# A change to a kernel

A Trainium2 kernel in raw Bass. Each change is traced through the code before it is run; then its result is given, and at the end why.

## The inputs

From the reference program:

~~~python
D_MODEL = 1024
BATCH = 1
SEQ = 512
DEPTH = 1
CHUNK = 64
CONV_CH = D_MODEL
CONV_WIDTH = 31
SG_WIDTH = D_MODEL
SG_HEADS = 8
SG_HEAD_DIM = SG_WIDTH // SG_HEADS
SG_BLOCK = 128
N_GROUPS = 4
EXPERTS_PER_GROUP = 8
N_EXPERTS = N_GROUPS * EXPERTS_PER_GROUP
TOP_K = 2
D_EXPERT = D_MODEL // 2
EXPERT_BLOCK = 256
IN_COLS = 2 * CONV_CH + 2 * SG_WIDTH + 2 * D_MODEL
EPS = 1e-6
N_HEADS_A = 8
HEAD_DIM_A = 64
N_IDX_HEADS = 16
IDX_DIM = 64
TOPK_MAX = 256
N_HEADS_B = 8
QK_NOPE_DIM = 64
QK_ROPE_DIM = 32
V_DIM_B = 64
Q_LORA = 384
KV_LORA = 256
D_MIX = N_HEADS_A * HEAD_DIM_A + N_HEADS_B * V_DIM_B
D_FF = 2816
ROPE_THETA = 10000.0
Q_BLOCK = 128
PROJ_SIZES = (
    N_HEADS_A * HEAD_DIM_A,
    HEAD_DIM_A,
    HEAD_DIM_A,
    N_IDX_HEADS * IDX_DIM,
    IDX_DIM,
    N_IDX_HEADS,
    Q_LORA,
    KV_LORA,
    QK_ROPE_DIM,
)
D_PROJ = sum(PROJ_SIZES)
_drawn_inputs = setup_inputs
def setup_inputs(seed=0):
    out = dict(first_inputs(seed))
    for name, value in second_inputs(seed + 1).items():
        if name != "x":
            out[name + "_2"] = value
    return out
def setup_inputs(seed=0):
    import zlib
    import numpy as np
    out = dict(_drawn_inputs(seed))
    spreads = {}
    factors = {'conv_ln_g': 2.897,
     'sg_ln_g': 3.708,
     'sg_ln_b': 3.307,
     'b_sg': 4.55,
     'b_router_group': 3.818,
     'b_router_expert': 4.312,
     'g_q_lat_2': 5.801,
     'g_kv_lat_2': 3.269,
     'g_ffn2_2': 3.158}
    for name, (base, spread) in spreads.items():
        noise = np.random.default_rng([zlib.crc32(name.encode()), seed]).standard_normal(out[name].shape)
        drawn = base * np.exp(spread * noise) if base else spread * noise
        out[name] = __import__('jax').numpy.asarray(drawn.astype(out[name].dtype))
    for name, factor in factors.items():
        out[name] = (out[name] * factor).astype(out[name].dtype)
    return out
~~~

## The kernel

This version passes the check below. Parts that the changes do not touch are left out, as marked.

~~~python
from contextlib import ExitStack
import numpy as np
import concourse.bass as bass
from concourse import mybir
P = 128
T = 512
TT = T // P
D = 1024
KT = D // P
EPS = 1e-6
CONV_W = 31
PAD = CONV_W - 1
HEADS_SG = 8
DVE_CONV = 6
N_OWN = D // P - DVE_CONV
SG_CHUNK = 64
GROUPS, PER_GROUP = 4, 8
EXPERTS = GROUPS * PER_GROUP
D_EXP = 512
TOP = 2
CAP, CAP_BITS = 64, 6
PASSES = (TOP * T) // CAP + EXPERTS
FF = 2816
FT = FF // P
HALF = D // 2
HALF_T = T // 2
BIG = 1.0e5
NEG = -1.0e30
FAR = -3.0e38
MARK = -3.3e38
AWAY = 99.0
HA, HDA, HI, HB = 8, 64, 16, 8
NOPE, ROPE, VB = 64, 32, 64
QL, KVL = 384, 256
C_QA, C_KA, C_VA, C_QI = 0, 512, 576, 640
C_KI, C_WI, C_CQ, C_CKV, C_KR = 1664, 1728, 1744, 2128, 2384
NARROW = 384
TOPK = 128
RAW, SPLIT = 4, 2
WSLOTS = 3
CK, CN = 2, 512
F32 = mybir.dt.float32
F32R = mybir.dt.float32r
I32 = mybir.dt.int32
ALU = mybir.AluOpType
ACT = mybir.ActivationFunctionType
AX = mybir.AxisListType
C_IN, G_IN, N_IN = 0, 0, 12
C_SGO, G_SGO = 48, 12
C_CVO, G_CVO = 56, 14
C_WO, G_WO = 64, 16
C_UP = [72, 186]
G_UP = [18, 38]
N_UP = 11
C_DN = [116, 230]
G_DN = [29, 49]
C_MIX, G_MIX, N_MIX = 158, 31, 5
C_MO, G_MO = 178, 36
PRODUCTS = ("A11B11", "S3T3", "A12B21", "S2T2", "A22T4", "S1T1", "S4B22")
QUARTERS = {0: (0, 0), 2: (1, 0), 6: (1, 1)}
TERM_OF = {1: 0, 3: 1, 4: 2, 5: 3}
# ... lines 62 to 67 stand in the diff
K_CB = 640
K_IOTA = 1152
K_TOK = 1216
K_HALF = 1220
K_CA = 1224
K_SA, K_CBT, K_SB = K_CA + T, K_CA + 2 * T, K_CA + 3 * T
K_N = K_CA + 4 * T
K_Q = K_N
K_I2 = K_Q + P + 2 * T
K_ALL = K_I2 + T
def constants():
    c = np.zeros((P, K_ALL), np.float32)
    p = np.arange(P)
    c[:, K_ID:K_ID + P] = np.eye(P)
    c[:, K_ONE:K_ONE + P] = 1
    c[:, K_UP:K_UP + P] = p[:, None] < p[None, :]
    def rotation(starts, half):
        m = np.zeros((P, P), np.float32)
        for s in starts:
            for j in range(half):
                m[s + half + j, s + j] = -1
                m[s + j, s + half + j] = 1
        return m
    c[:, K_RA:K_RA + P] = rotation((0, HDA), HDA // 2)
    c[:, K_RB:K_RB + P] = rotation((NOPE,), ROPE // 2)
    c[:, K_CB + 384:K_CB + 512] = np.where(p[None, :] <= p[:, None], 0, NEG)
    c[:, K_IOTA:K_IOTA + 64] = np.arange(64)
    c[:, K_TOK:K_TOK + TT] = p[:, None] + P * np.arange(TT)
    c[:, K_HALF] = p // CAP
    def angles(dim):
        inv = np.float32(10000.0) ** (-np.arange(0, dim, 2, dtype=np.float32) / np.float32(dim))
        return np.arange(T, dtype=np.float32)[None, :] * inv.astype(np.float32)[:, None]
    a = angles(HDA)[p % (HDA // 2)]
    c[:, K_CA:K_CA + T], c[:, K_SA:K_SA + T] = np.cos(a), np.sin(a)
    b = angles(ROPE)[p % (ROPE // 2)]
    rope = ((p >= NOPE) & (p < NOPE + ROPE))[:, None]
    c[:, K_CBT:K_CBT + T] = np.where(rope, np.cos(b), 1)
    c[:, K_SB:K_SB + T] = np.where(rope, np.sin(b), 0)
    c[:, K_Q:K_Q + P] = rotation(range(0, P, ROPE), ROPE // 2)
    c[:, K_Q + P:K_Q + P + T], c[:, K_Q + P + T:K_I2] = np.cos(b), np.sin(b)
    c[:, K_I2:K_ALL] = 2 * np.arange(T)
    return c
def program(nc, A, out):
    with ExitStack() as ctx:
        def sb(name, n, dt=F32):
            return ctx.enter_context(nc.sbuf_tensor(name, [P, n], dt))
        def sem(name):
            return ctx.enter_context(nc.semaphore(name))
        NR = GROUPS + EXPERTS
        const = sb("const", K_N)
        vec = sb("vec", 432)
        wr_ = sb("w_router", KT * NR + NR)
        scatter_row = sb("scatter_row", PASSES + 4, I32)
        sched = sb("schedule", 2 * PASSES + 3 + EXPERTS, I32)
        e_int = sb("expert_of_pass", 2 * PASSES, I32)
        mix_gain = sb("mix_gain", 8)
        g_cur = [sb(f"gather_now{b}", 1, I32) for b in range(2)]
        s_cur = [sb(f"scatter_now{b}", 1, I32) for b in range(2)]
        pos_i = sb("slot_of_token", TT * TOP, I32)
        row_gain = sb("gathered_row_gain", 8)
        gather_row = sb("gather_row", PASSES + 4, I32)
        eps_t = sb("eps", 3)
        sb("up_to_a_boundary", 5)
        xT_ = sb("xT", KT * T)
        raw_ = sb("w_raw", RAW * CK * CN)
        with nc.sbuf_tensor("expert_down_third", [P, 2 * SPLIT * CK * CN], F32) as wd3_:
            pass
        whi_ = sb("w_hi", SPLIT * CK * CN, F32R)
        wlo_ = sb("w_lo", SPLIT * CK * CN, F32R)
        stat_mean = sb("stat_mean", T)
        stat_std = sb("stat_std", T)
        eps_col = eps_t[:, 0:1]
        sq_ = sb("sq", 2 * T)
        junk = sb("unused_squares", T)
        def tiles(t, n=T):
            return t[:, :].rearrange("p (k n) -> p k n", n=n)
        xT, sq = tiles(xT_), tiles(sq_)
        raw = raw_[:, :].rearrange("p (s k n) -> p s k n", s=RAW, k=CK)
        whi = whi_[:, :].rearrange("p (s k n) -> p s k n", s=SPLIT, k=CK)
        wlo = wlo_[:, :].rearrange("p (s k n) -> p s k n", s=SPLIT, k=CK)
# ... lines 148 to 172 left out
        with ExitStack() as c1:
# ... lines 174 to 178 left out
            with ExitStack() as c2:
# ... lines 180 to 182 left out
                dx_ = c2.enter_context(nc.sbuf_tensor("down_operands", [P, DSLOTS * 4 * HALF_T], F32R))
# ... lines 184 to 202 left out
        dxh, dxl = (dx_[:, :].rearrange("p (s f k n) -> p s f k n", s=DSLOTS, f=2, k=CK)[:, :, f] for f in range(2))
# ... lines 204 to 251 left out
        w_lo = sem("w_lo_ready")
        w_used = sem("w_used")
# ... lines 254 to 301 left out
        def square(eng, src, gain=1.0):
            if cnt["sq_act"] >= 2:
                eng.wait_ge(sq_u, cnt["sq_act"] - 1)
            eng.activation(sq[:, cnt["sq_act"] % 2, :], src, ACT.Square, scale=gain).then_inc(sq_r, 1)
            cnt["sq_act"] += 1
        def squares(eng, src, tile_wait, n=KT, gain=None):
            for k in range(n):
                tile_wait(k)
                square(eng, src[:, k, :], 1.0 if gain is None else gain[:, k:k + 1])
# ... lines 311 to 328 left out
        def rows_ready(eng, stage, half, t):
            if stage % 2 and half and t != 1:
                eng.wait_ge(x1_r, rows_before(stage, 1) + (1 if t else 2))
            elif stage % 2 or t == TT - 1:
# ... lines 333 to 335 left out
        def turn_half(eng, bt, half, ready=None, ts=range(TT)):
            for t in ts:
                if ready is not None:
# ... lines 339 to 352 left out
        def square_row(eng, out, src, total):
            eng.wait_ge(rsq_r, cnt["rsq"])
            eng.activation(out, src, ACT.Square, accum_out=total).then_inc(rsq_r, 1)
# ... lines 356 to 395 left out
        def load_chunk(eng, c, slot, src, second=None, n2=0):
            if not isinstance(c, int) or c >= RAW:
                eng.wait_ge(w_lo, c - RAW + 1)
            if second is None:
                eng.dma_start(raw[:, slot, :, :], src).then_inc(w_raw[slot], 16)
            else:
                eng.dma_start(raw[:, slot, :, 0:CN // 2], src).then_inc(w_raw[slot], 16)
                eng.dma_start(raw[:, slot, :, CN // 2:CN], second).then_inc(w_raw2[slot], 16)
        def split_hi(eng, c0, k, i=0, step=0, up=None, n=CN):
            slot = (c0 + k) % RAW
            eng.wait_ge(w_raw[slot], 16 * ((c0 + k) // RAW + 1) + i * (16 * step // RAW))
            if up is not None:
                eng.wait_ge(w_raw2[slot], 16 * (up // RAW + 1) + i * (16 * step // RAW))
            if step or c0 + k >= SPLIT:
                eng.wait_ge(w_used, c0 + k - SPLIT + 1 + i * step)
            eng.activation(whi[:, (c0 + k) % SPLIT, :, 0:n], raw[:, slot, :, 0:n], ACT.Copy).then_inc(w_hi, 1)
        def split_lo(eng, c0, k, i=0, step=0, n=CN):
            slot, s = (c0 + k) % RAW, (c0 + k) % SPLIT
            eng.wait_ge(w_hi, c0 + k + 1 + i * step)
            eng.tensor_tensor(wlo[:, s, :, 0:n], raw[:, slot, :, 0:n], whi[:, s, :, 0:n].bitcast(F32),
                              ALU.subtract).then_inc(w_lo, 1)
# ... lines 417 to 420 left out
        def mul_chunk(eng, c0, k, g, kts, xh, xl, first, last, i=0, step=0, ms=range(4)):
            s = (c0 + k) % SPLIT
            eng.wait_ge(w_lo, c0 + k + 1 + i * step)
# ... lines 424 to 428 left out
            mm.then_inc(w_used, 1)
        def mul_group(eng, c0, g, xh, xl, i=0, step=0):
            if step or g >= 2:
                eng.wait_ge(evac[g % 2], seen(g) - 1 + i * (step // 8))
            for k in range(4):
                mul_chunk(eng, c0, k, g, (2 * k, 2 * k + 1), xh, xl, k == 0, k == 3, i, step)
# ... lines 435 to 456 left out
        def stat(o, t=None):
            return small[:, o:o + TT] if t is None else small[:, o + t:o + t + 1]
        def row(name, n):
            src = A[name]
            src = src.rearrange("o h q -> o (h q)") if len(src.shape) == 3 else src
            return src.to_broadcast([P, n])
        def x1_ready(eng, half, t):
            rows_ready(eng, 0, half, t)
        def sp_vectors(sp):
            for name, (o, n) in at.items():
                src = A[name]
                src = src.rearrange("(k p) -> k p", p=P) if len(src.shape) == 1 else \
                    src.rearrange("o (k p) -> (o k) p", p=P)
                sp.dma_start(vec_rows[o % P:o % P + n, o // P, :], src).then_inc(vec_in, 16)
# ... lines 471 to 530 left out
        def mul_rows(eng, c, g, kts, xh, xl, first, last):
            s = c % SPLIT
            eng.wait_ge(w_lo, c + 1)
# ... lines 534 to 542 left out
            mm.then_inc(w_used, 1)
        def pe_block1(pe):
# ... lines 545 to 577 left out
            def turn_rows(src, t):
                b = (4, 6, 0, 2)[t]
                for k in range(KT):
                    mm = pe.transpose(psum[:, b + k // 4, (k % 4) * P:(k % 4 + 1) * P], src[:, k, t * P:(t + 1) * P], ident)
# ... lines 582 to 611 left out
            def first_chunk():
                s = C_IN % SPLIT
                pe.wait_ge(w_lo, C_IN + 1)
# ... lines 615 to 619 left out
                mm.then_inc(w_used, 1)
# ... lines 621 to 691 left out
        def act_block1(act):
            def read_group(g):
                act.wait_ge(w_used, C_IN + 4 * g + 4)
# ... lines 695 to 721 left out
            def square_rows(src, i, mean, sum_):
# ... lines 723 to 725 left out
                act.activation(row_squares, src[:, t, :], ACT.Square, bias=stat(mean, t), accum_out=stat(sum_, t)).then_inc(
# ... lines 727 to 823 left out
        def dve_block1(dve):
# ... lines 825 to 845 left out
            def read_glu(g):
                dve.wait_ge(w_used, C_IN + 4 * g + 4)
# ... lines 848 to 853 left out
            done = [0]
            def convolve(n):
                for i in range(done[0], min(done[0] + n, KT * (CONV_W - 1))):
# ... lines 857 to 866 left out
                done[0] += n
# ... lines 868 to 895 left out
            def read_gated(g, name, gate_):
                dve.wait_ge(w_used, 4 * g + 4)
# ... lines 898 to 972 left out
        def residual_rows(dve, stage, half, used, scale=None, ts=range(TT)):
            g = ROWS_G[stage] + half
            for t in ts:
                if t < TT - 1:
                    dve.wait_ge(row_done, (TT - 1) * (stage + half) + stage // 2 + t + 1)
                else:
                    dve.wait_ge(w_used, used)
                rows = rows_tok[:, t, half * HALF:half * HALF + HALF]
                if scale is None:
# ... lines 982 to 986 left out
        moe = {n: sem("moe_" + n) for n in (
            "h_tok", "h_dram", "routed", "table",
            "tables", "x_t", "x", "gu", "act", "prod", "h_t", "h", "y", "pass", "done", "begun", "sums", "drained", "pair", "prepared", "hot", "spread", "gu_half")}
# ... lines 990 to 1036 left out
        def expert_rows(name, e, k):
            src = A[name].rearrange("o e (h p k) n -> (o e) p h k n", p=P, k=k)
            return src[e] if isinstance(e, int) else src[bass.ds(e, 1)].rearrange("o p h k n -> p (o h) k n")
        def load_gate_up(sp, e, b, hs=(0, 1)):
            for h in hs:
                landed = (w_gu, w_gu2)[h]
                for w, name in enumerate(("w_expert_gate", "w_expert_up")):
                    src = A[name].rearrange("o e (h p k) n -> (o e) h p k n", p=P, k=KT // 2)
                    src = src[e, h] if isinstance(e, int) else src[bass.ds(e, 1), h].rearrange("o p k n -> p (o k) n")
                    sp.dma_start(wgu[b][:, w, h * KT // 2:(h + 1) * KT // 2, :], src).then_inc(landed[b], 16)
# ... lines 1047 to 1057 left out
        def sp_moe(sp):
            sp.wait_ge(w_used, C_WO)
# ... lines 1060 to 1064 left out
            sp.wait_ge(w_used, C_WO + 8)
# ... lines 1066 to 1074 left out
            def end_of(i, b):
                o = S_END + WSLOTS * i + b
                place = sched[0:1, o:o + 1] if isinstance(i, int) else sched[0:1, bass.ds(o, 1)]
# ... lines 1078 to 1095 left out
            sp.wait_ge(moe["done"], 1)
# ... lines 1097 to 1103 left out
        def logits_part(pe, k):
            if k < 4:
                pe.wait_ge(xt_a, k + 1)
            elif k % 2 == 0:
# ... lines 1108 to 1116 left out
        def pe_moe(pe):
# ... lines 1118 to 1141 left out
            def turn(n, b):
                pe.wait_ge(gathered[b], 16 * (n // 2 + 1) if isinstance(n, int) else n * 8 + (16 - 8 * b))
                if not isinstance(n, int) or n >= 2:
# ... lines 1145 to 1148 left out
            def gate_up(n, b, w, halfway, turns):
                for k in range(KT):
                    if k == KT // 2:
                        if halfway is not None:
# ... lines 1153 to 1161 left out
            def down(n, b, w):
# ... lines 1163 to 1168 left out
            def turns_of(n):
                return pe.value_load(sched[0:1, n:n + 1] if isinstance(n, int) else sched[0:1, bass.ds(S_TURN + n, 1)],
                                     min_val=0, max_val=EXPERTS // WSLOTS)
            def slot_of(n):
                return pe.value_load(sched[0:1, S_SLOT + n:S_SLOT + n + 1] if isinstance(n, int)
# ... lines 1174 to 1193 left out
            def second_half(n, b):
                turns, slot = turns_of(n), slot_of(n)
                def down_of(w):
                    pe.wait_ge(w_dn[w], turns * 16 + 16)
                    down(n, b, w)
                pe.wait_ge(moe["h"], n + 1)
                if not isinstance(n, int) or n >= 2:
# ... lines 1201 to 1214 left out
            pe.sem_inc(moe["pass"], 1)
# ... lines 1216 to 1250 left out
        def act_moe(act):
# ... lines 1252 to 1267 left out
            def pass2(n, b):
                act.wait_ge(moe["gu"], n + 2)
                if not isinstance(n, int) or n >= 2:
# ... lines 1271 to 1293 left out
        def dve_moe(dve):
            dve.wait_ge(tables_in, 48)
            dve.tensor_tensor(both_gains, gain_of("norm_final_g"), gain_of("g_ffn1_2"), ALU.mult).then_inc(gain_r, 1)
            dve.wait_ge(w_lo, C_WO + 8)
# ... lines 1298 to 1416 left out
            def weighted(n, b):
                dve.wait_ge(moe["pass"], n + 2)
                if not isinstance(n, int) or n >= 2:
                    dve.wait_ge(scattered[b], (n - b) * 8)
                w = row_weight[:, n:n + 1] if isinstance(n, int) else row_weight[:, bass.ds(n, 1)]
# ... lines 1422 to 1437 left out
            n = last_pair(dve)
            h_in(n, 0)
            product(n + 1, 1)
            dve.sem_inc(moe["drained"], 1)
            for t in range(TT):
                sum_rows(dve, t)
        def sum_rows(dve, t):
            dve.wait_ge(y_in[t], 16)
            dve.tensor_tensor(rows_tok[:, t, :], y_tok[:, t, 0, :], rows_tok[:, t, :], ALU.add).then_inc(moe["pair"], 1)
            dve.wait_ge(moe["pair"], 2 * t + 1)
            dve.tensor_tensor(rows_tok[:, t, :], y_tok[:, t, 1, :], rows_tok[:, t, :], ALU.add).then_inc(moe["pair"], 1)
        def sum_last(dve, t):
            dve.wait_ge(moe["spread"], t + 1)
            dve.wait_ge(moe["pair"], 2 * t + 2)
            b = (4 + 2 * t) % 8
            if t < TT - 1:
                dve.tensor_tensor(rows_tok[:, t, :], psum[:, b:b + 2, :].rearrange("p b n -> p (b n)"), rows_tok[:, t, :],
                                  ALU.add).then_inc(moe["sums"], 1)
                return
            for q in range(2):
                cols = slice(q * T, q * T + T)
                dve.tensor_tensor(rows_tok[:, t, cols], psum[:, b + q, :], rows_tok[:, t, cols], ALU.add).then_inc(
                    moe["sums"], 1)
        def pool_moe(pool):
            pool.wait_ge(lg_u, KT)
            pool.memset(ar1[:, 24576:25600], 0.0).then_inc(idx_r, 1)
            pool.wait_ge(moe["tables"], 1)
            pool.wait_ge(moe["h_dram"], 16 * TT)
            def gather(n, b):
                if not isinstance(n, int) or n >= 2:
                    pool.wait_ge(moe["x_t"], n - 1)
                if isinstance(n, int) and n < 2:
                    now = gather_row[:, n:n + 1]
                    pool.sem_inc(idx_r, 1)
                else:
                    g = gather_row[:, n:n + 1] if isinstance(n, int) else gather_row[:, bass.ds(n, 1)]
                    now = g_cur[b][:, 0:1]
                    pool.tensor_copy(g_cur[b][:, :], g).then_inc(idx_r, 1)
                    pool.wait_ge(idx_r, 4 if isinstance(n, int) and n == 2 else 2 * n - 1)
                pool.sem_inc(moe["begun"], 1)
                pool.indirect_dma_start(xg[b], None, h_dram[:, :], bass.IndirectOffsetOnAxis(ap=now, axis=0),
                                        bounds_check=2 * T - 1, oob_is_err=False).then_inc(gathered[b], 16)
            def scatter(n, b):
                s = scatter_row[:, n:n + 1] if isinstance(n, int) else scatter_row[:, bass.ds(n, 1)]
                if not isinstance(n, int) or n >= 2:
                    pool.wait_ge(scattered[b], (n - b) * 8)
                pool.tensor_copy(s_cur[b][:, :], s).then_inc(idx_r, 1)
                pool.wait_ge(idx_r, 2 * n + 6)
                pool.wait_ge(moe["y"], n + 1)
                pool.sem_inc(moe["begun"], 1)
                pool.indirect_dma_start(y_dram[:, :], bass.IndirectOffsetOnAxis(ap=s_cur[b][:, 0:1], axis=0), y_row[b], None,
                                        bounds_check=2 * TOP * T - 1, oob_is_err=False).then_inc(scattered[b], 16)
            pool.wait_ge(moe["prepared"], 64)
            pool.wait_ge(idx_r, 1)
            gather(0, 0)
            gather(1, 1)
            gather(2, 0)
            pool.wait_ge(moe["tables"], 2)
            def two(i):
                for b in range(2):
                    gather(2 * i + 3 + b, 1 - b)
                    scatter(2 * i + b, b)
            two(0)
            total = pool.value_load(sched[0:1, S_END + EXPERTS - 1:S_END + EXPERTS], min_val=EXPERTS, max_val=PASSES)
            with pool.Fori(1, PASSES // 2) as i:
                with pool.If(i * 2 + 2 < total):
                    two(i)
            n = last_pair(pool)
            for b in range(2):
                pool.wait_ge(scattered[b], n * 8)
                pool.wait_ge(gathered[b], n * 8 + (32 - 16 * b))
            pool.sem_inc(moe["done"], 1)
            pool.wait_ge(moe["prepared"], 80)
            for b in range(2):
                pool.tensor_copy(token_col[:, b:b + 1], gather_row[:, bass.ds(n + b, 1)]).then_inc(idx_r, 1)
                pool.wait_ge(idx_r, 2 * n + 5 + 2 * b)
                pool.sem_inc(moe["begun"], 1)
                pool.tensor_scalar(hot_of[b], junk[:, :], const[:, K_HALF:K_HALF + 1], token_col[:, b:b + 1], ALU.add,
                                   ALU.is_equal).then_inc(idx_r, 1)
            pool.wait_ge(idx_r, 2 * n + 8)
            pool.sem_inc(moe["hot"], 2)
        fgate_r = sem("ffn_gate_ready")
        sums_r = sem("token_sums_ready")
        terms_r = [sem(f"weight_terms_ready{j}") for j in range(2)]
        terms = [[nc.dram_tensor(f"weight_terms{j}{n}", (P, N_UP, CN), F32, kind="Internal").ap() for n in range(4)]
                 for j in range(2)]
        dx_hi = sem("down_operand_hi_ready")
        dx_lo = sem("down_operand_lo_ready")
        first_kept = sem("down_first_product_kept")
        joined = sem("down_sums_joined")
        fscaled_r = sem("ffn_gate_scaled")
        fprod_r = sem("ffn_products_scaled")
        diag = ar3[:, 24576:25088]
        kept = sq_[:, :].rearrange("p (t n) -> p t n", t=2)
        row_junk = ar3[:, 8192:9216]
        over_root = stat_std[:, :].unsqueeze(1).to_broadcast([P, 2, T])
        def pair_size(m):
            return min(CK, N_UP - CK * m)
        def down_weights(j):
            return A[f"w{j + 1}_down_2"].rearrange("o (k e p) n -> p e (o k) n", e=2, p=P)
        def weight_quarter(down, m, e, half):
            return down[:, e, CK * m:CK * m + pair_size(m), half * CN:half * CN + CN]
        def term(j, n, m):
            return terms[j][n][:, CK * m:CK * m + pair_size(m), :]
        def weights_of(down, j, prod, m):
            if prod in QUARTERS:
                return weight_quarter(down, m, *QUARTERS[prod])
            return term(j, TERM_OF[prod], m)
        def raw_of_down(j, x):
            return raw[:, (C_DN[j] + x) % RAW, 0:pair_size(x % N_CH), :]
        def operand_of(x):
            prod, m = x // N_CH, x % N_CH
            ks, first, second = slice(CK * m, CK * m + pair_size(m)), slice(0, HALF_T), slice(HALF_T, T)
            return (act[:, ks, 0, first], act[:, ks, 0, second], act[:, ks, 1, first], s2[:, ks, :],
                    act[:, ks, 1, second], s1[:, ks, :], s4[:, ks, :])[prod]
        def down_slots(x):
            s, n = x % DSLOTS, pair_size(x % N_CH)
            third = hlo_[:, 4 * T:8 * T].rearrange("p (f k n) -> p f k n", f=2, k=CK)
            high, low = (whi[:, s], wlo[:, s]) if s < SPLIT else (third[:, 0], third[:, 1])
            return high[:, 0:n, :], low[:, 0:n, :], dxh[:, s, 0:n, :], dxl[:, s, 0:n, :]
        def sp_ffn(sp, j):
            gate = A[f"w{j + 1}_gate_2"].rearrange("o (k p) n -> p (o k) n", p=P)
            up = A[f"w{j + 1}_up_2"].rearrange("o (k p) n -> p (o k) n", p=P)
            down = A[f"w{j + 1}_down_2"].rearrange("o (k p) n -> p (o k) n", p=P)
            H = CN // 2
            def load_group(g, i=0, ks=range(4)):
                c = (g + 2 * i) * H
                cols = slice(c, c + H) if isinstance(c, int) else bass.ds(c, H)
                for k in ks:
                    load_chunk(sp, C_UP[j] + 4 * g + k + 8 * i, (C_UP[j] + k) % RAW, gate[:, 2 * k:2 * k + 2, cols],
                               up[:, 2 * k:2 * k + 2, cols])
            if j == 0:
                sp.wait_ge(moe["drained"], 1)
                load_group(0, ks=(0,))
                sp.wait_ge(moe["spread"], 1)
                load_group(0, ks=(1,))
                sp.wait_ge(moe["spread"], TT)
                load_group(0, ks=(2, 3))
                load_group(1)
            with sp.Fori(1 - j, N_UP // 2) as i:
                for g in range(2):
                    load_group(g, i)
            load_group(N_UP - 1)
            down = down_weights(j)
            sp.wait_ge(terms_r[j], TERMS)
            for x in range(N_DN):
                prod, m = x // N_CH, x % N_CH
                sp.wait_ge(w_lo, C_DN[j] + x - RAW + 1)
                sp.dma_start(raw[:, (C_DN[j] + x) % RAW, 0:pair_size(m), :], weights_of(down, j, prod, m)).then_inc(
                    w_raw[(C_DN[j] + x) % RAW], 16)
            if j:
                sp.wait_ge(joined, 16)
# ... lines 1590 to 1614 stand in the diff
                k = g + 2 * i
                k = slice(k, k + 1) if isinstance(k, int) else bass.ds(k, 1)
                n = N_SUM_OPS * j + 4 * g + 8 * i
                a11, a12 = act[:, k, 0, 0:HALF_T], act[:, k, 1, 0:HALF_T]
                a21, a22 = act[:, k, 0, HALF_T:T], act[:, k, 1, HALF_T:T]
                pool.tensor_tensor(a21, a11, a21, ALU.subtract).then_inc(sums_r, 1)
                pool.wait_ge(sums_r, n + 1)
                pool.tensor_tensor(s2[:, k, :], a22, a21, ALU.add).then_inc(sums_r, 1)
                pool.wait_ge(sums_r, n + 2)
                pool.tensor_tensor(s4[:, k, :], s2[:, k, :], a12, ALU.subtract).then_inc(sums_r, 1)
                pool.tensor_tensor(s1[:, k, :], s2[:, k, :], a11, ALU.subtract).then_inc(sums_r, 1)
            token_sums(0)
            token_sums(1)
# ... lines 1628 to 1633 stand in the diff
                turn_half(pe, 4, 0, lambda t: pe.wait_ge(moe["sums"], max(t + 1, 2)))
                hold_clock(pe, 0, 2)
                def second_halves(t):
                    pe.wait_ge(lo_r, 4 * KT + 4)
                    pe.wait_ge(moe["sums"], TT + 1)
                first_group(pe, C_UP[j], G_UP[j], 4, second_halves, 3)
            else:
                first_group(pe, C_UP[j], G_UP[j], 6, lambda t: group_read(pe, G_MO + 1), 2)
            mul_groups(pe, C_UP[j] + 4, G_UP[j] + 1, N_UP - 1, hhi, hlo)
            banks = (4, 6, 0, 2, 4, 0, 2)
            group_read(pe, G_DN[j] - 2)
            for x in range(N_DN):
                prod, m = x // N_CH, x % N_CH
                if m == 0:
                    if prod == 2:
                        group_read(pe, G_DN[j] - 1)
                    if prod == 4:
                        pe.wait_ge(first_kept, j + 1)
                        pe.wait_ge(joined, 8 * j + 1)
                    if prod == 5:
                        pe.wait_ge(joined, 8 * j + 4)
                    if prod == 6:
                        pe.wait_ge(joined, 8 * j + 5)
                pe.wait_ge(w_lo, C_DN[j] + x + 1)
                pe.wait_ge(dx_lo, N_DN * j + x + 1)
                w_h, w_l, x_h, x_l = down_slots(x)
                n = pair_size(m)
                order = [(a, t) for t in range(2) for a in range(n)] if m == N_CH - 1 else \
                    [(a, t) for a in range(n) for t in range(2)]
                for a, t in order:
                    f, o = slice(t * P, t * P + P), psum[:, banks[prod] + t, :]
                    begin, end = m == 0 and a == 0, m == N_CH - 1 and a == n - 1
                    pe.matmul(o, x_h[:, a, f], w_h[:, a, :], start=begin, stop=False)
                    pe.matmul(o, x_l[:, a, f], w_h[:, a, :], start=False, stop=False)
                    mm = pe.matmul(o, x_h[:, a, f], w_l[:, a, :], start=False, stop=end)
                    if x == N_DN - 1 and t == 0:
                        mm.then_inc(row_done, 1)
                mm.then_inc(w_used, 1)
                if j == 0 and x == 6 * N_CH + 2:
                    group_read(pe, G_DN[0])
                    turn_half(pe, 4, 0)
        def act_ffn(act, j):
            def gate(g, i=0):
                act.wait_ge(fscaled_r, N_UP * j + g + 1 + 2 * i)
                act.activation(gated[:, g % 2, :, :], gated[:, g % 2, :, :], ACT.Silu).then_inc(fgate_r, 1)
            def group(g, i=0, step=0, ks=range(4)):
                for k in ks:
                    if k == 3 and g:
                        gate(g - 1, i)
                    split_hi(act, C_UP[j] + 4 * g, k, i, step, up=16 + 4 * N_UP * j + 4 * g + k)
            group(0, ks=(0,))
            if j == 0:
                for t in range(TT):
                    if t == TT - 1:
                        act.wait_ge(gain_r, 2)
                        turned_high(act, 4, 4, both_gains, range(4))
                    act.wait_ge(moe["sums"], t + 1 if t < TT - 1 else TT + 1)
                    square_row(act, row_junk, rows_tok[:, t, :], stat(X_SQ, t))
                group(0, ks=(1,))
                act.wait_ge(rsq_r, cnt["rsq"])
                act.activation(stat(X_INV), stat(X_SQ), ACT.Sqrt, bias=eps_col, scale=1.0 / D).then_inc(rroot_r, 1)
                group(0, ks=(2,))
                turned_high(act, 4, 4, both_gains, range(4, KT))
                for t in range(TT):
                    if t == 2:
                        group(0, ks=(3,))
                    act.wait_ge(x3_r, t + 1)
                    square_row(act, row_junk, rows_tok[:, t, :], stat(V_SQ, t))
                act.wait_ge(rsq_r, cnt["rsq"])
                act.activation(stat(V_INV), stat(V_SQ), ACT.Sqrt, bias=eps_col, scale=1.0 / D).then_inc(rroot_r, 1)
            else:
                square_half(act, 2, 1, range(TT - 1))
                group(0, ks=(1,))
                square_half(act, 2, 1, (TT - 1,))
                root_of_halves(act, 5)
                group(0, ks=(2,))
                turned_high(act, 6, 4, gain_of("g_ffn2_2"), range(4, KT))
                group(0, ks=(3,))
            group(1, ks=(0, 1))
            group(1, ks=(2, 3))
# ... lines 1714 to 1717 left out
            for x in range(N_DN):
                prod, m = x // N_CH, x % N_CH
                w_h, _, x_h, _ = down_slots(x)
                r = C_DN[j] + x
                act.wait_ge(w_raw[r % RAW], 16 * (r // RAW + 1))
                act.wait_ge(w_used, C_DN[j] + (x - 1 if x < SPLIT else x - 2 if x >= DSLOTS else 0))
# ... lines 1724 to 1731 left out
                if x == N_CH + 2:
                    act.wait_ge(w_used, C_DN[j] + N_CH)
# ... lines 1734 to 1736 left out
                if j == 0 and x == 6 * N_CH + 4:
                    act.wait_ge(w_lo, C_DN[0] + 6 * N_CH)
                    turned_high(act, 5, 4, gain_of("g_mix_2"), range(4))
        def dve_ffn(dve, j):
            def scaled(g, i=0):
                dve.wait_ge(w_used, C_UP[j] + 4 * g + 4 + 8 * i)
                b = 4 * ((G_UP[j] + g) % 2)
                dve.tensor_tensor(gated[:, g % 2, :, :], psum[:, b:b + 2, :], over_root, ALU.mult).then_inc(fscaled_r, 1)
            def products(g, i=0):
# ... lines 1746 to 1750 left out
                kt = slice(kt, kt + 2) if isinstance(kt, int) else bass.ds(kt, 2)
                dve.tensor_tensor(act_tiles[:, kt, :], gated[:, g % 2, :, :], psum[:, b:b + 2, :],
                                  ALU.mult).then_inc(evac[g % 2], 1)
            def group(g, i=0, step=0):
                for k in range(4):
                    if k == 1 and g == 1 and isinstance(i, int):
                        spread_read(dve, 1 + 2 * j, 4)
                    split_lo(dve, C_UP[j] + 4 * g, k, i, step)
# ... lines 1759 to 1796 left out
            def add_bank(used, b, rows, scale=0.5):
                dve.wait_ge(w_used, C_DN[j] + used)
# ... lines 1799 to 1803 left out
            def after(x):
# ... lines 1805 to 1817 left out
                if x == 4 * N_CH + 2:
                    dve.wait_ge(w_used, C_DN[j] + 4 * N_CH)
# ... lines 1820 to 1840 left out
            def last_rows():
                for t in range(2):
                    if t == 0:
                        dve.wait_ge(row_done, 2 * (TT - 1) * (j + 1) + j + 1)
                    else:
                        dve.wait_ge(w_used, C_DN[j] + N_DN)
# ... lines 1847 to 1849 left out
            for x in range(N_DN):
# ... lines 1851 to 1853 left out
                dve.wait_ge(w_hi, C_DN[j] + x + 1)
                dve.tensor_tensor(w_l, raw_of_down(j, x), w_h.bitcast(F32), ALU.subtract).then_inc(w_lo, 1)
# ... lines 1856 to 1933 left out
        def sp_mix(sp):
            wv = A["w_in_2"].rearrange("o (k p) n -> p (o k) n", p=P)
            def cols(k, dst, src, n, s):
                slot = (C_MIX + k) % RAW
                sp.dma_start(raw[:, slot, :, dst:dst + n], wv[:, 2 * (k % 4):2 * (k % 4) + 2, src:src + n]).then_inc(s, 16)
            with nc.allow_non_contiguous_dma(reason="narrow columns"):
                for k in range(4):
                    sp.wait_ge(w_lo, C_MIX + k - RAW + 1)
                    cols(k, 0, C_KA, 64, w_raw[(C_MIX + k) % RAW])
                    for dst, src, n in ((64, C_KI, 64), (128, C_VA, 64), (192, C_KR, ROPE), (224, C_WI, 2 * HI),
                                        (256, C_CKV, P)):
                        cols(k, dst, src, n, kv_cols[k % 4])
# ... lines 1946 to 1948 left out
            for k in range(12, 16):
                sp.wait_ge(w_lo, C_MIX + k - RAW + 1)
                cols(k, 0, C_CKV + P, P, w_raw[(C_MIX + k) % RAW])
                cols(k, P, C_CQ, QL, kv_cols[k % 4])
            sp.wait_ge(w_used, C_MIX)
# ... lines 1954 to 1967 left out
            for g in range(2):
                for k in range(4):
                    load_chunk(sp, C_MO + 4 * g + k, (C_MO + k) % RAW,
                               wo[:, 2 * MO_K[k]:2 * MO_K[k] + 2, CN * g:CN * g + CN])
                    if g == 1 and k == 1:
                        sp.wait_ge(w_used, C_MIX + 20)
# ... lines 1974 to 2027 left out
        def pe_mix(pe):
            first_group(pe, C_MIX, G_MIX, 5, lambda t: group_read(pe, G_DN[0] + 1), 2, range(3))
            def rotate_rows(rs):
                group_read(pe, G_MIX + rot_group[rs[0]])
                for r in rs:
                    src, kind = ropes[r]
                    pe.matmul(psum[:, rot_bank[r], :], rot_of[kind], src, start=True, stop=True).then_inc(mx["rot"], 1)
# ... lines 2035 to 2119 left out
            for u in range(len(units) + 6):
# ... lines 2121 to 2124 left out
                elif u < len(units) and u % 2 == 0:
# ... lines 2126 to 2238 left out
        def dve_mix(dve):
            dsts = [ar3[:, 2560:4096], ar3[:, 18688:20736], ar3[:, 20736:22784], ar3[:, 4096:6144], ar3[:, 0:2048]]
            def read_group(g):
                dve.wait_ge(w_used, C_MIX + 4 * g + 4)
# ... lines 2243 to 2261 left out
            def rotated(r):
                src = ropes[r][0]
                dve.wait_ge(mx["rot_read"], r + 1)
                dve.wait_ge(mx["cos"], r + 1)
                if r:
                    dve.tensor_tensor(src, cos_at(r), pr[:, r % 3, :], ALU.add).then_inc(mx["rope"], 1)
# ... lines 2268 to 2313 left out
            done = 0
            def choose_to(n):
                nonlocal done
                while done < n:
                    choose(done)
                    done += 1
# ... lines 2320 to 2415 left out
        def pool_mix(pool):
            pool.wait_ge(tables_in, 48)
            pool.wait_ge(w_used, C_MIX)
# ... lines 2419 to 2551 left out
~~~

## The check

Each version is built for the chip and then run in the instruction-level simulator with its race detector on. The run must end, and the outputs must be finite and agree with the reference within bounds. A version can fail by a data race, a semaphore race, a deadlock, NaN or inf, wrong values, a read of memory that it has not written, or a refusal by the build. The simulator fills memory that was never written with NaN and refuses most reads of bytes that still belong to an earlier tile.

## Change 1, to the kernel above

~~~diff
--- before.py
+++ after.py
@@ -62,6 +62,8 @@
 N_CH = (N_UP + 1) // 2
 N_DN = len(PRODUCTS) * N_CH
 DSLOTS, TERMS = 3, 16 * 8 * N_CH
+TERM_STEPS = ((0, (0, 1)), (1, (0, 0)), (2, (1, 0)), (3, (0, 1)), (0, (1, 1)), (3, (0, 0)), (1, 0), (2, 1))
+TERMS_AHEAD, TERMS_FROM = 2, 16
 ROWS_G = (G_WO, G_DN[0], G_MO, G_DN[1])
 TURNED = (19, 32, 39)
 K_ID, K_ONE, K_UP, K_RA, K_RB = 0, 128, 256, 384, 512
@@ -1590,25 +1592,21 @@
                 sp.dma_start(sq_[:, :], A["g_final_2"].rearrange("(o d) -> o d", o=1).to_broadcast([P, D])).then_inc(
                     tables_in, 16)
         N_SUM_OPS = 4 * N_UP
+        def term_step(pool, j, n):
+            step, m = n // N_CH, n % N_CH
+            down = down_weights(j)
+            to, source = TERM_STEPS[step]
+            src = weight_quarter(down, m, *source) if isinstance(source, tuple) else term(j, source, m)
+            if n in (4 * N_CH, 6 * N_CH, 7 * N_CH):
+                pool.wait_ge(terms_r[j], 16 * n)
+            elif n >= TERMS_AHEAD:
+                pool.wait_ge(terms_r[j], 16 * (n - TERMS_AHEAD + 1))
+            pool.dma_start(term(j, to, m), src, accum_op=ALU.add if step >= 4 else ALU.bypass).then_inc(terms_r[j], 16)
         def pool_terms(pool, j):
-            down = down_weights(j)
-            def term_dma(n, src, step=None):
-                for m in range(N_CH):
-                    pool.dma_start(term(j, n, m), src(m), accum_op=ALU.bypass if step is None else ALU.add).then_inc(
-                        terms_r[j], 16)
-            def quarter(e, half):
-                return lambda m: weight_quarter(down, m, e, half)
-            term_dma(0, quarter(0, 1))
-            term_dma(1, quarter(0, 0))
-            term_dma(2, quarter(1, 0))
-            term_dma(3, quarter(0, 1))
-            pool.wait_ge(terms_r[j], 4 * N_CH * 16)
-            term_dma(0, quarter(1, 1), 1)
-            term_dma(3, quarter(0, 0), 1)
-            pool.wait_ge(terms_r[j], 6 * N_CH * 16)
-            term_dma(1, lambda m: term(j, 0, m), 1)
-            pool.wait_ge(terms_r[j], 7 * N_CH * 16)
-            term_dma(2, lambda m: term(j, 1, m), 1)
+            if j == 0:
+                pool.wait_ge(w_used, TERMS_FROM)
+            for n in range(8 * N_CH):
+                term_step(pool, j, n)
         def pool_ffn(pool, j):
             def token_sums(g, i=0):
                 pool.wait_ge(evac[g % 2], seen(G_UP[j] + g) + i)
@@ -1628,6 +1626,7 @@
             with pool.Fori(1, (N_UP - 1) // 2) as i:
                 for g in range(2):
                     token_sums(g, i)
+            pool.wait_ge(w_lo, C_DN[j] + N_CH)
             token_sums(N_UP - 1)
         def pe_ffn(pe, j):
             if j == 0:
~~~

### Trace

1. The diff, hunk by hunk.
 - Constants: `TERM_STEPS` (eight entries), `TERMS_AHEAD = 2` and `TERMS_FROM = 16`.
 - `pool_terms`: the closure that issued whole phases becomes `term_step(pool, j, n)`, one DMA per n. It touches `terms[j][0..3]` in DRAM, the down weights and semaphore `terms_r[j]`. For j == 0 there is a new `pool.wait_ge(w_used, TERMS_FROM)`.
 - `pool_ffn`: a new `pool.wait_ge(w_lo, C_DN[j] + N_CH)` before `token_sums(N_UP - 1)`. That call touches `act`, `s1`, `s2`, `s4` and `sums_r`.

2. Sizes. `N_UP = 11`, so `N_CH = 6`, and `range(8 * N_CH)` is 48 steps. `TERMS = 16 * 8 * 6 = 768`, which equals 48 increments of 16. SP's `sp.wait_ge(terms_r[j], TERMS)` still names the full total. The last chunk, m = 5, has `pair_size(5) = min(2, 11 - 10) = 1`. `term` and `weight_quarter` both use it, so the shapes agree.

3. Do the table entries match the old calls? The old order was:
 - term 0 from (0,1), term 1 from (0,0), term 2 from (1,0), term 3 from (0,1);
 - then, added, term 0 from (1,1) and term 3 from (0,0);
 - then term 1 from term 0, and term 2 from term 1.
 The table lists exactly that. The tuple test selects `weight_quarter` and an integer selects `term(j, source, m)`. `accum_op` is `bypass` for steps 0 to 3 and `add` from 4 on. The values are unchanged if the order holds. An accumulating DMA must be issued from GpSimd, and it is.

4. Is each accumulate ordered after what it reads and rewrites?
 - At n = 24 the wait is 16 * 24 = 384, with 24 DMAs issued. It is the full count, so terms 0 to 3 have landed.
 - Steps 24 to 35 add to terms 0 and 3, each chunk once. Both were covered by that wait.
 - At n = 36 the wait is 576 with 36 issued: again full, so step 6 may read term 0.
 - At n = 42 the wait is 672 with 42 issued: full, so step 7 may read term 1.
 DRAM data therefore does not depend on the other waits, and no data race appears here.

5. Are the other waits well defined? The line is `pool.wait_ge(terms_r[j], 16 * (n - TERMS_AHEAD + 1))`. By hand:
 - n = 0 and n = 1: no wait, two DMAs issued, and 32 increments can arrive.
 - n = 2: wait for 16. DMAs 0 and 1 are both in flight on `terms_r[0]`. The 16 may be all of DMA 0, all of DMA 1, or eight from each.
 - n = 3: wait for 32 with three issued (48 possible). DMA 2 can supply part of the 32.
 - n = 25: wait for 16 * 24 = 384, already reached at n = 24, so nothing new.
 - n = 26: wait for 400 with 26 issued (416 possible). DMAs 24 and 25 compete again.
 - n = 47: wait for 736 with 47 issued (752 possible). DMAs 45 and 46 compete.
 Most trips thus wait for a value one DMA short of what has been issued.

6. Could queue order make the counts unambiguous? All these DMAs are issued from Pool. The Trainium skill's page on DMA bandwidth and descriptors says the sixteen engines finish independently and each posts its own +1. It warns that with two DMAs in flight on one semaphore, a threshold for the first can be filled by early completions of the second. It asks for one semaphore per in-flight slot. Issuing from one queue is therefore not an ordering of completions. Nothing between DMA n-2 and DMA n-1 waits for the former, so the ambiguity stays open.

7. Does the printed code elsewhere follow the separated form? `w_raw[slot]` is a semaphore per slot, and `load_chunk` waits on `w_lo` before reusing one. `gathered[b]` and `scattered[b]` are per buffer. The removed lines waited at `4 * N_CH * 16`, `6 * N_CH * 16` and `7 * N_CH * 16`, each the full number issued. None of them was a partial count, so the partial count is new with this change.

8. Is the ambiguity harmless because the waits only pace the queue? For values it is, by step 4. The check however counts a semaphore race separately: a wait that different increments can meet. n = 2 is literally that case, with threshold 16 and two unordered sources of 16.

9. `pool.wait_ge(w_used, TERMS_FROM)`: `w_used` passes 16 when the fourth group of the first projection is consumed. The callers of `pool_terms` are left out, so its place relative to Pool's block 1 work cannot be seen. PE and DVE advance `w_used` and `w_lo` in order through C_IN chunks 0 to 47. A deadlock would need Pool work due before chunk 16 to stand behind this wait, and no printed line shows that.

10. `pool.wait_ge(w_lo, C_DN[j] + N_CH)`: for j = 0 this is 116 + 6 = 122, incremented by DVE at x = 5. Could x = 0 to 5 need the last `token_sums`?
 - Those x are prod 0, whose operand is `act[:, ks, 0, first]`. The sums only read it: a21, s2, s4 and s1 are the outputs.
 - SP must first pass `terms_r[j] >= 768`. That needs `pool_terms(j)` ahead of this point on Pool; the callers are left out.
 - ACT at x = 5 waits `w_used` for C_DN + 3, so PE needs x = 2 only.
 - PE waits `dx_lo` up to x, also prod 0. The first operand that needs the sums is prod 1, at x = 6, after the increment to 122.
 DVE's own lines 1851 to 1853 are left out; on the printed lines there is no cycle. For j = 1 the value is 230 + 6 = 236, with the same reasoning.

11. Does delaying `token_sums(10)` break a reader? Consumers of s2 and a21 wait in left-out lines, and `N_SUM_OPS` counts are unchanged. The late in-place write of a21 for k = 10 touches columns `HALF_T:T`, while prod 0 reads `0:HALF_T`. They are disjoint. `w_lo` has a single DVE sequence of increments, so this wait is not ambiguous on the printed lines.

12. Weighing. The two placement questions of steps 9 and 10 stay open but have no line showing a fault. The pacing wait is certain on every schedule: at n = 2, `terms_r[0] >= 16` is issued with DMAs 0 and 1 both outstanding, and either can satisfy it. Data would come out right, so the failure forecast is a semaphore race, met first in `pool_terms(pool, 0)`. The remaining doubt is whether the detector credits same-queue DMAs with an order.

Verdict before the run: it fails with a semaphore race (chance of passing: 22 in 100).

### Result

The version failed with a semaphore race.

~~~text
SemaphoreRace: Pool (I-1040) waits for semaphore $200 weight_terms_ready0 >= 16, which can be met by Pool (I-1037) (incremented it to 16) and also by Pool (I-1038) (incremented it to 32): on hardware the wait may pass after either.
~~~

## Trying a fix

Steps 5 and 8 of the trace found it: I-1040 is the wait of n = 2 for 16 on `weight_terms_ready0`; I-1037 and I-1038 are the DMAs of n = 0 and n = 1. Each wait between DMAs must name every increment issued so far.

~~~diff
--- before.py
+++ after.py
@@ -1598,8 +1598,6 @@
             to, source = TERM_STEPS[step]
             src = weight_quarter(down, m, *source) if isinstance(source, tuple) else term(j, source, m)
-            if n in (4 * N_CH, 6 * N_CH, 7 * N_CH):
+            if n and n % TERMS_AHEAD == 0:
                 pool.wait_ge(terms_r[j], 16 * n)
-            elif n >= TERMS_AHEAD:
-                pool.wait_ge(terms_r[j], 16 * (n - TERMS_AHEAD + 1))
             pool.dma_start(term(j, to, m), src, accum_op=ALU.add if step >= 4 else ALU.bypass).then_inc(terms_r[j], 16)
         def pool_terms(pool, j):
~~~

Waits now stand at even n from 2 on and name 16 * n, all that n DMAs can give, so at most two remain in flight on `terms_r[j]`. The phase starts 24, 36 and 42 are even and keep their full waits; SP still gets 768. No semaphore is added. The doubt is a fault hidden behind this one: the new waits on `w_used` and `w_lo` rest partly on left-out lines, with no cycle in the printed ones. Chance of passing: 83 in 100.

The patched version passed the check.

The run confirms that the full totals clear the message and that both added placement waits pass; it was not run on a chip. This cures the fault and keeps a limit of two in flight on each `terms_r[j]`. It gives up the rolling overlap: both DMAs of a pair must land before the next pair starts. "Each wait between DMAs must name every increment" is too strong: at n = 25, 384 of 400 was safe, being already reached at n = 24.

## Why change 1 failed

The deciding rule is in the message: a wait that two unordered increments can meet. The Trainium skill's page on DMA gives the hardware ground. Before the change, every Pool wait on `terms_r` named a full total. In the failing version only pacing was loose: the waits at n = 24, 36 and 42 and SP's wait for 768 were full totals, so by the code and that page the term data would be right on a chip; not run.

The trace in hindsight. The forecast was right. Step 5 decided it by writing out n = 2 with two DMAs outstanding, and step 6 refused queue order as completion order. Step 4 rightly kept the data safe through the full totals 384, 576 and 672.

Step 6 is too general in "Nothing between DMA n-2 and DMA n-1 waits for the former". For n = 25, 37 and 43 the full wait at 24, 36 or 42 stands between the two; for n = 2, the case in the message, the sentence holds.

Step 10 holds, and the margin is wider than its x = 6: the delayed `token_sums(N_UP - 1)` writes k = 10, which is m = 5, so the first operand that needs that call is at x = 11.

Steps 9, 10 and 11 leaned on left-out lines. The patched version keeps both added waits and passes, which settles their deadlock doubts in the simulator. The message settles step 12's doubt: no same-queue order was credited.

To carry over. When a change paces DMAs with a lagging count on one semaphore, compare each threshold with the total already issued on it: anything less than the full total can be met by a later DMA, unless each increment left out of the count is ordered after those counted, as the full wait at n = 24 does for n = 25. Waiting for the full total before each new batch avoids this, and so does one semaphore per in-flight slot, waited at its full total.
